# A change to a kernel

A Trainium2 kernel in raw Bass. Each change is traced through the code before it is run; then its result is given, and at the end why.

## The inputs

From the reference program:

~~~python
D_MODEL = 1024
BATCH = 1
SEQ = 512
DEPTH = 2
N_MIXERS = 2
N_META = 16
N_S5_LAYERS = (DEPTH + N_MIXERS - 1) // N_MIXERS
N_ATTN_LAYERS = DEPTH // N_MIXERS
S5_GROUP = 16
S5_GROUPS = D_MODEL // S5_GROUP
S5_STATE = 64
DT_MIN = 1e-3
DT_MAX = 1e-1
DA_HEADS = 8
DA_HEAD_DIM = D_MODEL // DA_HEADS // 2
DA_V_DIM = 2 * DA_HEAD_DIM
ROPE_THETA = 10000.0
Q_BLOCK = 128
D_FF = 256 * ((int(8 * D_MODEL / 3) + 255) // 256)
CONV_WIDTH = 3
EPS = 1e-6
kernel_name = "hybrid_s5_diffattn_convffn"
~~~

The reference program's inputs, by name, type and shape:

~~~text
x: float32 [1, 512, 1024]
meta_tokens: float32 [16, 1024]
norm_mix_gain: float32 [2, 1024]
norm_ffn_gain: float32 [2, 1024]
s5_a_re: float32 [1, 64, 64]
s5_a_im: float32 [1, 64, 64]
s5_log_dt: float32 [1, 64]
s5_b_re: float32 [1, 64, 64, 16]
s5_b_im: float32 [1, 64, 64, 16]
s5_c_re: float32 [1, 64, 16, 64]
s5_c_im: float32 [1, 64, 16, 64]
s5_d: float32 [1, 1024]
s5_w_glu: float32 [1, 1024, 2048]
s5_b_glu: float32 [1, 2048]
attn_w_qkv: float32 [1, 1024, 3072]
attn_lambda: float32 [1, 4, 64]
attn_subln_gain: float32 [1, 128]
attn_w_o: float32 [1, 1024, 1024]
ffn_w_up: float32 [2, 1024, 5632]
ffn_conv_w: float32 [2, 3, 5632]
ffn_conv_b: float32 [2, 5632]
ffn_w_down: float32 [2, 2816, 1024]
final_norm_gain: float32 [1024]
~~~

## The kernel

This version passes the check below. Parts that the changes do not touch are left out, as marked.

~~~python
import math
from contextlib import ExitStack
import numpy as np
import concourse.bass as bass
from concourse import mybir
F32 = mybir.dt.float32
F32R = mybir.dt.float32r
ACT = mybir.ActivationFunctionType
ALU = mybir.AluOpType
AX = mybir.AxisListType
P = 128
D = 1024
CT = D // P
META = 16
SEQ = 512
L = META + SEQ
# ... lines 17 to 21 left out
NK = L // T
BG = P // GC
HEADS, HD = 8, 64
# ... lines 25 to 27 left out
U_GLU, U_UP0, U_DN0, U_QKV, U_WO, U_UP1, U_DN1, U_END = 0, 16, 60, 84, 108, 116, 160, 184
ALL = ((0, 264), (264, 264))
FROM12 = ((12, 258), (270, 258))
FROM16 = ((16, 256), (272, 256))
TILES = ((0, META),) + tuple((META + P * i, P) for i in range(SEQ // P))
NT = len(TILES)
NQ = NT - 1
NS = HEADS * NQ
# ... lines 36 to 43 left out
FREE = 1
def shape_constants():
# ... lines 46 to 54 left out
    inv = (10000.0 ** (-np.arange(half, dtype=np.float32) / np.float32(half))).astype(np.float32)
    ang = (np.arange(L, dtype=np.float32)[None, :] * inv[:, None]).astype(np.float32)
# ... lines 57 to 61 left out
        self.eng, self.sem, self.base, self.k = eng, sem, 0, 0
# ... lines 63 to 72 left out
def build(nc, inp, out):
# ... lines 74 to 76 left out
    with ctx:
        def sem(name):
            return ctx.enter_context(nc.semaphore(name))
# ... lines 80 to 86 left out
        hT = at("hT", [P, CT, L], F32)
        O_HG = top[0]
        hgH = at("hgH", [P, CT, L], F32R)
        hgL = at("hgL", [P, CT, L], F32R)
        O_ACTH = top[0]
        actH = at("actH", [P, FT, L], F32R)
        O_ACTL = top[0]
        actL = at("actL", [P, FT, L], F32R)
# ... lines 95 to 103 left out
        rstd = at("rstd", [P, L], F32)
        acc = at("acc", [P, L], F32)
        sqt = at("sqt", [P, L], F32)
        u = at("u", [P, 2, L + 2], F32)
        cg = at("cg", [P, L], F32)
        cv = at("cv", [P, L], F32)
        vstage = at("vstage", [P, 4, P], F32)
        tiny = at("tiny", [P, 640], F32)
        O_SPARE = top[0]
        cs = at("cs", [P, 2, L], F32, offset=O_SPARE)
        fgain = at("fgain", [P, D], F32, offset=O_SPARE)
        qk = at("qk", [P, 4, L], F32, offset=O_ACTH)
        qk0 = at("qk0", [P, 2 * HEADS, META], F32, offset=O_ACTH + 4 * L)
        O_VTOK = O_ACTH + 4 * L + 2 * HEADS * META
        vtok = at("vtok", [P, NT, D], F32, offset=O_VTOK)
        O_OT = O_VTOK + NT * D
        oH = at("oH", [P, CT, L], F32R, offset=O_OT)
        oL = at("oL", [P, CT, L], F32R, offset=O_OT + CT * L)
        o_att = [O_OT + 2 * CT * L]
        def att(name, shape, dt=F32):
# ... lines 124 to 126 left out
            assert o_att[0] <= O_ACTL + FT * L
            return t
        Pb = att("Pb", [P, 2, L])
        Ab = att("Ab", [P, L])
        AT = att("AT", [P, NT, P])
        Ob = att("Ob", [P, 2, NQ, P])
        On = att("On", [P, NQ, P])
        S0 = att("S0", [META, 2, HEADS, META])
        P0 = att("P0", [META, 2, HEADS, META])
        A0 = att("A0", [META, HEADS, META])
        AT0 = att("AT0", [META, HEADS, META])
        O0 = att("O0", [META, HEADS, P])
        ON0 = att("ON0", [META, HEADS, P])
        f0 = att("f0", [META, 128])
# ... lines 141 to 147 left out
        ident, swap64, swap32, mask = (cst[:, i * P:(i + 1) * P] for i in range(4))
        sgn, nsgn = cst[:, 512:513], cst[:, 513:514]
        ps = ctx.enter_context(nc.psum_tensor("ps", [P, 8, 512], F32))
        def pspan(slot, spans):
            return ps[:, 2 * slot:2 * slot + 2, 0:spans[0][1]]
        def span(ap, spans):
            t0, w = spans[0]
            return ap[:, t0:t0 + 2 * w].rearrange("p (a b) -> p a b", a=2)
# ... lines 156 to 162 left out
            b0, b1 = score_base(i)
            return ps_row[:, b0:2 * b1 - b0].rearrange("p (c k) -> p c k", c=2)[:, :, 0:sum(TILES[i + 1])]
        def probs_at(i):
            return ps[:, 3, 0:(i + 1) * P], (ps[0:META, 3, 256:384], ps[0:META, 3, 256:384],
                                             ps[0:META, 3, 384:512], ps[0:META, 2, 128:256])[i]
        def out_at(i):
            return ps[:, 3, 384:512] if i < 2 else ps[:, 2, 0:P]
        def turned(h):
# ... lines 171 to 178 stand in the diff
        w_used = sem("w_used")
        glu_w = inp["s5_w_glu"]
        qkv_w, wo_w = inp["attn_w_qkv"], inp["attn_w_o"]
        up_w, down_w = inp["ffn_w_up"], inp["ffn_w_down"]
        def cols(mat, c0, r0=0, nk=8):
            return mat[r0:r0 + nk * P, ds(c0, P)].rearrange("(k p) c -> p k c", p=P)
        def load_unit(sp, n, src, slot, nk=8):
            if not isinstance(n, int) or n >= 2:
# ... lines 187 to 193 left out
        def split_lo(pool, n, slot, nk=8):
            pool.wait_ge(w_hi, n + 1)
            nc.gpsimd.tensor_tensor(wL[:, slot, 0:nk], raw[:, slot % 2, 0:nk], wH[:, slot, 0:nk].bitcast(F32),
                                    ALU.subtract).then_inc(w_lo, 1)
        def unit_products(pe, n, slot, bank, xH, xL, spans, kt0, nk, first, last, ready=None):
            pe.wait_ge(w_hi, n + 1)
            pe.wait_ge(w_lo, n + 1)
            for k in range(nk):
# ... lines 202 to 204 left out
                for w, x, s0, s1 in ((wH, xH, True, False), (wH, xL, False, False), (wL, xH, False, True)):
                    for b, (t0, tw) in enumerate(spans):
                        mm = nc.tensor.matmul(ps[:, bank + b, 0:tw], w[:, slot, k, :], x[:, kt, t0:t0 + tw],
                                              start=first and k == 0 and s0,
# ... lines 209 to 219 left out
        regions = [[O_HG, O_ACTH], [O_ACTH + CT * L, O_ACTL], [O_ACTL + CT * L, O_ACTL + FT * L],
                   [O_WH + 2048, O_WH + 4096], [O_WL + 2048, O_WL + 4096], [O_SPARE, END],
                   [O_SCR + 128, O_SCR + 128 + 3 * L + 2 * (L + 2) + 2 * L - 8]]
# ... lines 223 to 277 left out
        inv = tiny[:, 16:24].rearrange("p (i c) -> p i c", c=2)
# ... lines 279 to 296 left out
        dve_seq = sem("dve_seq")
# ... lines 298 to 348 left out
        ta_set = sem("ta_set")
        tb_set = sem("tb_set")
        pw_set = sem("pw_set")
        pr_set = sem("pr_set")
        powers = sem("powers")
        cs_in = sem("cs_in")
        lam_in = sem("lam_in")
        fgain_in = sem("fgain_in")
# ... lines 357 to 362 stand in the diff
        v_set = sem("v_set")
        mask_set = sem("mask_set")
        head_in = sem("head_in")
        first = sem("first")
        sc_ps = sem("sc_ps")
        row_ps = sem("row_ps")
        max_set = sem("max_set")
        probs_set = sem("probs_set")
# ... lines 371 to 373 left out
        o_ps = sem("o_ps")
        o_set = sem("o_set")
        o_sq = sem("o_sq")
# ... lines 377 to 398 left out
        def input_powers(V, link, F, b, t):
# ... lines 400 to 405 left out
            V.tensor_tensor(F[:, :], F[:, :], t, ALU.add).then_inc(f_set, 1)
        block = ctx.enter_context(nc.Block())
        def ffn_loads(sp, l):
            nu, nd = (U_UP0, U_DN0) if l == 0 else (U_UP1, U_DN1)
            with sp.Fori(0, FT // 2) as i:
                for c in range(4):
                    load_unit(sp, i * 4 + (nu + c), cols(up_w[l], i * (2 * P) + ((c % 2) * FF + (c // 2) * P)), c)
            with sp.Fori(0, 2) as i:
# ... lines 414 to 418 left out
        def _(sp):
# ... lines 420 to 447 left out
            with sp.Fori(0, 2) as i:
# ... lines 449 to 457 left out
            sp.dma_start(cs[:, :].rearrange("p a t -> p (a t)"), consts[:, 514:514 + 2 * L]).then_inc(cs_in, 16)
            for n in range(3 * HEADS):
                load_unit(sp, U_QKV + n, cols(qkv_w[0], (n % 3) * D + (n // 3) * P), n % 4)
            with sp.Fori(0, 2) as i:
# ... lines 462 to 469 left out
        def _(pe):
# ... lines 471 to 475 left out
            for i, (src, n) in enumerate(((an[:, 0].rearrange("g a n -> g (a n)"), P),
# ... lines 477 to 479 left out
                mm = nc.tensor.transpose(ps[0:n, 1, i * G:(i + 1) * G], src, ident[0:G, 0:G])
            mm.then_inc(pro_ps, 1)
            pe.wait_ge(s_bn, 32)
            for c in range(GC):
                mm = nc.tensor.transpose(ps[:, 2 + c // 8, (c % 8) * G:(c % 8 + 1) * G],
                                         Bn[:, :, :].rearrange("g a n -> g (a n)")[:, c:2 * D:GC], ident[0:G, 0:G])
            mm.then_inc(pro_ps, 1)
            pe.wait_ge(s_cn, 32)
            for t in range(CT):
                mm = nc.tensor.transpose(ps[:, 4 + t // 4, (t % 4) * P:(t % 4 + 1) * P],
                                         Cn[:, t].rearrange("p a n -> p (a n)"), ident)
            mm.then_inc(pro_ps, 1)
            pe.wait_ge(s_vec, 16 * 8)
            for t, rows in enumerate((P, P, 96, 49)):
                mm = nc.tensor.transpose(ps[:, 0, t * P:t * P + rows], vstage[0:rows, t], ident[0:rows, 0:rows])
# ... lines 495 to 503 left out
            def x_transposes(b, par):
# ... lines 505 to 507 left out
                elif b == 0:
                    pe.wait_ge(pro_act, 3)
                for j in range(T):
                    mm = nc.tensor.transpose(ps[:, j // 4, (j % 4) * NK:(j % 4 + 1) * NK],
                                             xb[:, par, j], ident[0:NK, 0:NK])
# ... lines 513 to 515 left out
            def u_transposes(b, par):
# ... lines 517 to 521 left out
                for g in range(BG):
                    mm = nc.tensor.transpose(ps[:, 4 + g // 4, (g % 4) * NK:(g % 4 + 1) * NK],
                                             xn[:, g].rearrange("k j c -> k (j c)"), ident[0:NK, 0:NK])
                mm.then_inc(u_ps, 1)
                pe.wait_ge(f_set, b + 1)
                for g in range(BG):
                    mm = nc.tensor.transpose(ps[:, 2 + g // 4, (g % 4) * P:(g % 4 + 1) * P],
                                             F[:, g].rearrange("p j c -> p (j c)"), ident)
# ... lines 530 to 564 left out
            def z_transposes(b):
                pe.wait_ge(gelu_set, b + 1)
                for j in range(T):
                    mm = nc.tensor.transpose(ps[:, j // 4, (j % 4) * NK:(j % 4 + 1) * NK],
                                             Z2[:, j], ident[0:NK, 0:NK])
# ... lines 570 to 587 left out
            with pe.Fori(0, 2) as i:
# ... lines 589 to 606 left out
            def glu():
                with pe.Fori(0, 4) as i:
                    for q in range(2):
                        pe.wait_ge(glu_free, i * 2 + q + FREE)
                        for c in range(2):
                            unit_products(pe, i * 4 + 2 * q + c, 2 * q + c, (4, 0)[q] + 2 * c, actH, actL, ALL,
                                          0, 8, True, True, z_ready if c == 0 and q == 0 else None)
            def ffn(l, spans, spans_down):
# ... lines 615 to 629 left out
                with pe.Fori(0, FT // 2 - 1) as i:
# ... lines 631 to 633 left out
                with pe.Fori(0, 2) as i:
# ... lines 635 to 646 left out
                        y_transposes(i * 4, i * 4 + 4, 3)
            def y_transposes(ct, n, m):
                pe.wait_ge(h_new[3], n + FREE)
                free = n - 2 if m else ct
                pe.wait_ge(y_set, free + FREE)
                pe.wait_ge(y_sqs, free * 4 + FREE)
                for t in range(SEQ // P):
                    mm = nc.tensor.transpose(ps[:, m % 2, t * P:(t + 1) * P],
# ... lines 655 to 672 stand in the diff
                        pe.wait_ge(hg_lo[1], k + 1)
                    for w, x, s0, s1 in ((wH, hgH, True, False), (wH, hgL, False, False), (wL, hgH, False, True)):
                        for b, (t0, tw) in enumerate(ALL):
                            mm = nc.tensor.matmul(ps[:, unit_bank(n) + b, 0:tw], w[:, n % 4, k, :], x[:, k, t0:t0 + tw],
                                                  start=k == 0 and s0, stop=k == 7 and s1)
                if k1 == 8:
                    mm.then_inc(w_used, 1)
            def v_transposes(h):
                pe.wait_ge(v_norm, h + 1 + FREE)
                bank = unit_bank(3 * h + 2)
                for t, (t0, tn) in enumerate(TILES):
                    o = ps[0:tn, bank + 1, 0:P] if t == 0 else ps[:, bank, (t - 1) * P:t * P]
                    mm = nc.tensor.transpose(o, vt[:, t0:t0 + tn], ident)
                mm.then_inc(v_turned, 1)
            def scores(n):
# ... lines 688 to 692 left out
                if i == 0:
                    pe.wait_ge(qk_set, 2 * h + 3 + FREE)
                if i == NQ - 1 and h >= 2:
                    pe.wait_ge(o_lo, h - 1 + FREE)
                q, k = qk[:, h % 2], qk[:, 2 + h % 2]
# ... lines 698 to 714 left out
            def turn_head(h):
                pe.wait_ge(on_set, h + 1)
                pe.wait_ge(o_lo, h + FREE)
                if h >= HEADS - 2:
                    pe.wait_ge(probs_set, NS)
                for t in range(NQ):
                    mm = nc.tensor.transpose(turned(h)[:, t * P:(t + 1) * P], On[:, t], ident)
                mm.then_inc(ot_ps, 1)
            def first_scores():
                pe.wait_ge(qk_set, 2 * HEADS + 1 + FREE)
# ... lines 725 to 750 stand in the diff
                q_next, k_next, v_next = 3 * (h + 2), 3 * (h + 1) + 1, 3 * (h + 1) + 2
# ... lines 752 to 757 stand in the diff
                    o = probs_at(i)[1] if t == 0 else probs_at(i)[0][:, (t - 1) * P:t * P]
                    mm = nc.tensor.transpose(o, Ab[:, k0:k0 + kn], ident)
                mm.then_inc(pt_ps, 1)
                if n + 2 < NS:
                    scores(n + 2)
                if i == 0 and h >= 2:
                    turn_head(h - 2)
                if n == NS - 2:
                    turn_head(HEADS - 2)
                if i == 0 and more:
                    unit_part(k_next, 0, 4)
                elif i == 1 and more:
                    unit_part(v_next, 0, 3)
                elif i == 2 and more:
                    unit_part(v_next, 5, 7)
                elif i == 3 and more_q:
                    unit_part(q_next, 1, 5)
                if n == NS - NQ:
                    first_turned()
                if n == NS - NQ + 2:
                    first_back()
                if i == 0:
                    pe.wait_ge(v_set, h + 1 + FREE)
                pe.wait_ge(at_set, n + 1)
                for t in (*range(1, i + 2), 0):
                    kn = TILES[t][1]
                    mm = nc.tensor.matmul(out_at(i), AT[0:kn, t, :], vtok[0:kn, t, h * P:(h + 1) * P],
                                          start=t == 1, stop=t == 0)
                mm.then_inc(o_ps, 1)
                if i == 0 and more:
                    unit_part(k_next, 4, 8)
                elif i == 1 and more:
                    unit_part(v_next, 3, 5)
                elif i == 2 and more:
                    unit_part(v_next, 7, 8)
                    if more_q:
                        unit_part(q_next, 0, 1)
                elif i == 3 and more:
                    v_transposes(h + 1)
                    if more_q:
                        unit_part(q_next, 5, 8)
                if n == NS - NQ - 2:
                    first_scores()
                if n == NS - NQ:
                    first_output()
            def qkv_attention():
                unit_part(0, 0, 8)
# ... lines 805 to 816 stand in the diff
                def ready(kt):
                    if kt == 0:
                        pe.wait_ge(first, 13)
                    if kt == HEADS - 1:
                        turn_head(HEADS - 1)
                    pe.wait_ge(o_hi, kt + 1)
                    pe.wait_ge(o_lo, kt + 1 + FREE)
                for n in range(CT):
                    if n >= 4:
                        pe.wait_ge(h_new[2], n - 3 + FREE)
                    unit_products(pe, U_WO + n, n % 4, 2 * ((n + 2) % 4), oH, oL, ALL, 0, 8, True, True,
# ... lines 828 to 830 left out
            ffn(0, ALL, ALL)
# ... lines 832 to 835 left out
        def _(act):
            for s in (v_set, y_sqs):
# ... lines 838 to 954 left out
            with act.Fori(0, 2) as i:
# ... lines 956 to 964 left out
            def glu():
# ... lines 966 to 968 left out
                with act.Fori(0, 4) as i:
                    for q in range(2):
# ... lines 971 to 975 left out
                        nc.scalar.activation(span(cg, ALL), gate, ACT.Sigmoid,
                                             bias=PV[:, ds(i * 2 + (B_GLU + 8 + q), 1)]).then_inc(glu_sig, 1)
                        round_hg(0, i * 2 + q, i * 2 + (GAIN_FFN + q), (0, i * 2 + (q + 1)))
            def root(i):
                act.wait_ge(stat_ps[i], 1)
                nc.scalar.activation(span(sqt, ALL), ps[:, STAT[i]:STAT[i] + 2, 0:264], ACT.Sqrt, bias=eps_col,
                                     scale=1.0 / D).then_inc(stat_sqrt[i], 1)
            def ffn(l, spans, t0):
                nu, nd = (U_UP0, U_DN0) if l == 0 else (U_UP1, U_DN1)
                root(2 * l)
                with act.Fori(0, FT // 2) as i:
                    for q in range(2):
# ... lines 988 to 990 left out
                        nc.scalar.activation(cg[:, t0:], cg[:, t0:], ACT.Silu).then_inc(silu_set[l], 1)
                        act.wait_ge(act_set[l], i * 2 + (q + 1))
                        nc.scalar.activation(actH[:, ds(i * 2 + q, 1), t0:], cg[:, t0:].unsqueeze(1),
                                             ACT.Copy).then_inc(act_hi[l], 1)
                if l == 0:
                    with act.Fori(0, 2) as i:
# ... lines 997 to 1011 left out
            def out_squares(n):
                act.wait_ge(y_set, n + 1 + FREE)
                for t in range(SEQ // P):
                    if n + t:
                        act.wait_ge(y_sqs, 4 * n + t + FREE)
                    ins = nc.scalar.activation(ysq[:, :], ps[:, n % 2, t * P:(t + 1) * P], ACT.Square,
                                               accum_out=ysum[:, 4 * n + t:4 * n + t + 1])
                    ins.then_inc(y_sqs, 1)
# ... lines 1020 to 1029 stand in the diff
                split_hi(act, U_QKV + n + 4, n % 4, (U_QKV + n + 4) // 2)
            def v_out(h):
                act.wait_ge(v_turned, h + 1 + FREE)
                b = unit_bank(3 * h + 2)
                o = slice(h * P, (h + 1) * P)
                nc.scalar.activation(vtok[:, 1:NT, o], ps[:, b].rearrange("p (t c) -> p t c", c=P), ACT.Copy)
                nc.scalar.activation(vtok[0:META, 0:1, o], ps[0:META, b + 1:b + 2, 0:P], ACT.Copy).then_inc(v_set, 1)
            def exponentials(n):
                i = n % NQ
                act.wait_ge(max_set, n + 1)
                nk = sum(TILES[i + 1])
                for c in range(2):
                    ins = nc.scalar.activation(Pb[:, c, 0:nk], score_row(i, c), ACT.Exp, bias=nm[:, c:c + 1],
                                               scale=SCALE, accum_out=esum[:, c:c + 1])
                ins.then_inc(probs_set, 1)
            def attend(h, i):
                n = h * NQ + i
                more = h + 1 < HEADS
                if i < 2 and more:
                    rope_swap(3 * (h + 1) + i)
# ... lines 1050 to 1061 stand in the diff
                if n == NS - NQ + 1:
                    act.wait_ge(first, 8)
                    nc.scalar.activation(rt0, sq0, ACT.Sqrt, bias=eps_col[0:META], scale=1.0 / P).then_inc(first, 1)
                if n == NS - NQ + 2:
                    act.wait_ge(first, 11)
                    nc.scalar.activation(oH[:, :, 0:META], first_row, ACT.Copy, scale=sub_gain).then_inc(first, 1)
                act.wait_ge(o_set, n + 1)
                if n:
# ... lines 1070 to 1075 stand in the diff
                    v_out(h + 1)
            def head_root(h):
                act.wait_ge(o_sq, (h + 1) * NQ)
                nc.scalar.activation(hrt, hsq[h % 2], ACT.Sqrt, bias=eps_col, scale=1.0 / P).then_inc(sub_root, 1)
            def head_out(h):
                act.wait_ge(ot_ps, h + 1 + FREE)
                nc.scalar.activation(oH[:, h, META:L], turned(h), ACT.Copy, scale=sub_gain).then_inc(o_hi, 1)
            def qkv_attention():
                root(1)
                act.wait_ge(w_used, U_QKV)
                nc.scalar.activation(identB[:, :], ident, ACT.Copy)
                nc.scalar.activation(maskB[:, :], mask, ACT.Copy).then_inc(mask_set, 1)
                rope_swap(0)
                split_next(0)
# ... lines 1090 to 1097 stand in the diff
                act.wait_ge(qk_set, 2 * HEADS + 1 + FREE)
                act.dma_start(fgain[:, :], inp["final_norm_gain"].unsqueeze(0).broadcast_to([P, D])).then_inc(fgain_in, 16)
                head_root(HEADS - 1)
                head_out(HEADS - 1)
            def out_projection():
                with act.Fori(0, 2) as i:
                    for m in range(4):
                        split_hi(act, i * 4 + (U_WO + 4 + m), m, i * 2 + (U_WO // 2 + 2 + m // 2))
                        round_hg(2, i * 4 + m, i * 4 + (GAIN_FFN + 8 + m), (2, i * 4 + (m + 1)))
            glu()
            ffn(0, ALL, 0)
# ... lines 1109 to 1112 left out
            ffn(1, FROM12, META)
        @block.vector
        def _(dve):
            V = nc.vector
            link = Chain(dve, dve_seq)
            def cmul(e, lk, o, a, b, t):
# ... lines 1119 to 1123 left out
                lk(e.tensor_tensor(o[1], t[2], t[3], ALU.add))
            for s in (glu_free, *up_free, *h_new, qk_set, v_norm, o_lo, y_set):
# ... lines 1126 to 1138 left out
            link(V.tensor_scalar(sm[:, 12], sm[:, 11], 1.0 / TWO_PI, MAGIC, ALU.mult, ALU.add))
            link(V.tensor_scalar(sm[:, 13], sm[:, 12], MAGIC, None, ALU.subtract))
            link(V.scalar_tensor_tensor(sm[:, 14], sm[:, 13], -PI_A, sm[:, 11], ALU.mult, ALU.add))
            link(V.scalar_tensor_tensor(sm[:, 15], sm[:, 13], -PI_B, sm[:, 14], ALU.mult, ALU.add))
            link(V.scalar_tensor_tensor(sm[:, 14], sm[:, 13], -PI_C, sm[:, 15], ALU.mult, ALU.add))
            link(V.tensor_scalar(sm[:, 10], sm[:, 14], PI_MAX, -PI_MAX, ALU.min, ALU.max))
            link(V.scalar_tensor_tensor(sm[:, 15], sm[:, 10], -1.0, sm[:, 10], ALU.mult, ALU.max))
            V.tensor_scalar(sm[:, 6], sm[:, 15], -1.0, math.pi / 2, ALU.mult, ALU.add).then_inc(pro_dve_a, 1)
# ... lines 1147 to 1161 left out
            V.tensor_tensor(sm[:, 21], sm[:, 18], sm[:, 19], ALU.add)
# ... lines 1163 to 1167 left out
            V.tensor_tensor(sm[:, 27], sm[:, 22], sm[:, 23], ALU.add)
# ... lines 1169 to 1178 left out
            V.tensor_tensor(Bst[:, :, :], sc[0], sc[1], ALU.add)
# ... lines 1180 to 1185 left out
            V.tensor_scalar(ssq[:, 1], ssq[:, 0], 1.0 / D, EPS, ALU.mult, ALU.add).then_inc(x_ssq, 1)
# ... lines 1187 to 1207 left out
            def output_powers(b, par):
# ... lines 1209 to 1215 left out
                ins = V.tensor_tensor(e, e, t, ALU.add)
                ins.then_inc(e_set, 1)
                dve.wait_ge(e_set, b + 1)
            def rotation(b, par):
# ... lines 1220 to 1229 left out
                link(V.tensor_tensor(o, o, t, ALU.add))
            def kernel_diagonal(b):
# ... lines 1232 to 1234 left out
                link(V.tensor_tensor(d, ident[0:GC, 0:GC].unsqueeze(1).broadcast_to([GC, BG, GC]),
                                     dT[:, ds(b * BG, BG)].unsqueeze(2).broadcast_to([GC, BG, GC]), ALU.mult))
                V.tensor_tensor(k0, k0, d, ALU.add).then_inc(kp_set, 1)
# ... lines 1238 to 1242 left out
            def scan(b, par):
# ... lines 1244 to 1251 left out
                V.tensor_tensor_scan(flat(zst[:, :, :]), flat(R[:, :, :]), flat(zin[:, :, :]), 0.0,
                                     ALU.mult, ALU.add).then_inc(z_scanned, 1)
                dve.wait_ge(z_scanned, b + 1)
            def states(b, par):
# ... lines 1256 to 1260 left out
                V.tensor_tensor(Sst[:, :, :], rt1[:, :, :], rt2[:, :, :], ALU.add).then_inc(s_set, 1)
# ... lines 1262 to 1291 left out
            with dve.Fori(0, 2) as i:
# ... lines 1293 to 1303 left out
            def glu():
                dve.wait_ge(pv_set, 1)
                V.memset(acc[:, :], 0.0).then_inc(glu_free, 1)
                with dve.Fori(0, 4) as i:
                    for q in range(2):
                        p = i * 2 + q
                        dve.wait_ge(glu_sig, p + 1)
                        V.scalar_tensor_tensor(span(cv, ALL), ps[:, (4, 0)[q]:(4, 0)[q] + 2, 0:264],
                                               PV[:, ds(i * 2 + (B_GLU + q), 1)], span(cg, ALL),
                                               ALU.add, ALU.mult).then_inc(glu_free, 1)
                        dve.wait_ge(glu_free, p + 2 + FREE)
                        V.tensor_tensor(hT[:, ds(p, 1)], hT[:, ds(p, 1)], cv[:, :].unsqueeze(1),
                                        ALU.add).then_inc(h_new[0], 1)
                        split_gain(0, p, i * 2 + (GAIN_FFN + q), p + 1)
            def ffn(l, spans, spans_down, t0):
# ... lines 1319 to 1322 left out
                V.reciprocal(rstd[:, :], sqt[:, :]).then_inc(up_free[l], 1)
                dve.wait_ge(up_free[l], 1 + FREE)
                uin = [span(u[:, c, 2:2 + L], spans) for c in range(2)]
                c = (cg, cv)
                col = lambda i, k: PV[:, ds(i * 2 + k, 1)]
                with dve.Fori(0, FT // 2) as i:
                    link.enter(i, 6)
                    for q in range(2):
                        dve.wait_ge(w_used, i * 4 + (nu + 2 * q + 2))
                        V.tensor_tensor(uin[0], pspan(2 * (1 - q), spans), span(rstd, spans), ALU.mult)
                        V.tensor_tensor(uin[1], pspan(2 * (1 - q) + 1, spans), span(rstd, spans),
                                        ALU.mult).then_inc(up_free[l], 1)
                        dve.wait_ge(up_free[l], i * 2 + (q + 2) + FREE)
                        for k in range(2):
                            ins = V.tensor_scalar(c[k][:, t0:], u[:, k, 2 + t0:2 + L],
                                                  col(i, CONV_W + (3 * l + 2) * 2 * FT + k * FT + q),
                                                  col(i, CONV_B + l * 2 * FT + k * FT + q), ALU.mult, ALU.add)
                        link(ins)
                        for j in (1, 0):
                            for k in range(2):
                                ins = V.scalar_tensor_tensor(c[k][:, t0:], u[:, k, t0 + j:L + j],
                                                             col(i, CONV_W + (3 * l + j) * 2 * FT + k * FT + q),
                                                             c[k][:, t0:], ALU.mult, ALU.add)
# ... lines 1346 to 1349 left out
                        V.tensor_tensor(cg[:, t0:], cg[:, t0:], cv[:, t0:], ALU.mult).then_inc(act_set[l], 1)
                        dve.wait_ge(act_hi[l], i * 2 + (q + 1))
                        V.tensor_tensor(actL[:, ds(i * 2 + q, 1), t0:], cg[:, t0:].unsqueeze(1),
                                        actH[:, ds(i * 2 + q, 1), t0:].bitcast(F32), ALU.subtract).then_inc(act_lo[l], 1)
                link.leave(FT // 2)
                if l == 0:
                    with dve.Fori(0, 2) as i:
# ... lines 1357 to 1359 left out
                else:
                    with dve.Fori(0, 2) as i:
                        link.enter(i, 0)
                        for m in range(4):
# ... lines 1364 to 1369 left out
                            h = span(hT[:, ds(n, 1)].rearrange("p a t -> p (a t)"), spans_down)
                            V.tensor_tensor((cg, cv)[m % 2][:, 0:SEQ].rearrange("p (a b) -> p a b", a=2), h,
                                            pspan(2 + m % 2, spans_down), ALU.add).then_inc(h_new[3], 1)
# ... lines 1373 to 1377 left out
                    V.tensor_reduce(ytot, ysum.rearrange("p (n t) -> p t n", t=4), AX.X, ALU.add).then_inc(y_set, 1)
# ... lines 1379 to 1382 left out
                        V.tensor_scalar(ytok[:, t], ytok[:, t], yinv[:, t:t + 1], None, ALU.mult).then_inc(y_out, 1)
            def y_turned(n, m):
                if m == 0:
                    dve.wait_ge(fgain_in, 16)
                dve.wait_ge(yt_ps, n + 1 + FREE)
                V.tensor_tensor(ytok[:, :, ds(n * P, P)], ps[:, m % 2].rearrange("p (t c) -> p t c", c=P),
                                fgain[:, ds(n * P, P)].unsqueeze(1).broadcast_to([P, SEQ // P, P]),
                                ALU.mult).then_inc(y_set, 1)
# ... lines 1391 to 1400 stand in the diff
                V.tensor_tensor(span(vt, ALL), pspan(unit_bank(3 * h + 2) // 2, ALL), span(rstd, ALL),
                                ALU.mult).then_inc(v_norm, 1)
            def maxima(n):
                dve.wait_ge(sc_ps, n + 1)
                link(V.tensor_reduce(mx, score_rows(n % NQ), AX.X, ALU.max))
                V.tensor_scalar(nm, mx, -SCALE, None, ALU.mult).then_inc(max_set, 1)
            def difference(n):
                i = n % NQ
# ... lines 1409 to 1412 left out
                link(V.reciprocal(inv[:, i], esum))
                link(V.tensor_scalar(ratio, esum[:, 0:1], inv[:, i, 1:2], nlam, ALU.mult, ALU.mult))
                V.scalar_tensor_tensor(Ab[:, 0:nk], Pb[:, 1, 0:nk], ratio, Pb[:, 0, 0:nk],
                                       ALU.mult, ALU.add).then_inc(diff_set, 1)
                dve.wait_ge(diff_set, n + 1)
            def attend(h, i):
                n = h * NQ + i
                dve.wait_ge(pt_ps, n + 1)
                if n:
                    dve.wait_ge(o_ps, n)
                V.tensor_copy(AT[:, 1:i + 2], probs_at(i)[0].rearrange("p (t q) -> p t q", q=P))
                V.tensor_copy(AT[0:META, 0], probs_at(i)[1]).then_inc(at_set, 1)
                if n + 1 < NS:
                    difference(n + 1)
                if i < 2 and h + 1 < HEADS:
                    rope(3 * (h + 1) + i)
                if i == 3 and h + 1 < HEADS:
                    norm_v(h + 1)
                if n == NS - NQ - 1:
                    first_centred()
                if n == NS - NQ + 1:
# ... lines 1434 to 1449 stand in the diff
                    first_copied()
                if n == NS - NQ + 1:
                    first_norm()
                if n == NS - NQ + 2:
                    first_rest()
            def head_norm(h):
                dve.wait_ge(sub_root, h + 1)
                dve.wait_ge(o_set, (h + 1) * NQ)
                dve.wait_ge(ot_ps, h + FREE)
                link(V.reciprocal(hinv, hrt))
                V.tensor_tensor(On[:, :], Ob[:, h % 2], hinv.unsqueeze(2).broadcast_to([P, NQ, P]),
                                ALU.mult).then_inc(on_set, 1)
                dve.wait_ge(on_set, h + 1)
            def head_rest(h):
                dve.wait_ge(o_hi, h + 1)
                V.scalar_tensor_tensor(oL[:, h, META:L], turned(h), sub_gain, oH[:, h, META:L].bitcast(F32),
                                       ALU.mult, ALU.subtract).then_inc(o_lo, 1)
            def over(t, n):
# ... lines 1468 to 1474 stand in the diff
                dve.wait_ge(first, 3)
                link(V.tensor_reduce(sum0, P0[:, :], AX.X, ALU.add))
                link(V.reciprocal(inv0, sum0))
                link(V.tensor_tensor(ratio0, sum0[:, 0], inv0[:, 1], ALU.mult))
                link(V.tensor_scalar(ratio0, ratio0, nlam[0:META], None, ALU.mult))
                link(V.tensor_tensor(A0[:, :], P0[:, 1], over(ratio0, META), ALU.mult))
# ... lines 1481 to 1491 stand in the diff
            def first_norm():
                dve.wait_ge(first, 9)
                link(V.reciprocal(rinv0, rt0))
                V.tensor_tensor(ON0[:, :], O0[:, :], over(rinv0, P), ALU.mult).then_inc(first, 1)
            def first_rest():
                dve.wait_ge(first, 12)
                V.scalar_tensor_tensor(oL[:, :, 0:META], first_row, sub_gain, oH[:, :, 0:META].bitcast(F32),
                                       ALU.mult, ALU.subtract).then_inc(first, 1)
            def qkv_attention():
                dve.wait_ge(stat_sqrt[1], 1)
                dve.wait_ge(cs_in, 16)
                link(V.reciprocal(rstd[:, :], sqt[:, :]))
                V.tensor_tensor(cs[:, :], cs[:, :], rstd[:, :].unsqueeze(1).broadcast_to([P, 2, L]),
                                ALU.mult).then_inc(qk_set, 1)
                dve.wait_ge(qk_set, 1 + FREE)
# ... lines 1507 to 1510 left out
                rope(0)
                rope(1)
# ... lines 1513 to 1516 left out
                for n in range(NS):
                    attend(n // NQ, n % NQ)
                head_norm(HEADS - 1)
                head_rest(HEADS - 1)
            def out_projection():
                with dve.Fori(0, 2) as i:
                    for m in range(4):
                        n = i * 4 + m
                        dve.wait_ge(w_used, n + (U_WO + 1))
                        V.tensor_tensor(span(hT[:, ds(n, 1)].rearrange("p a t -> p (a t)"), ALL),
                                        span(hT[:, ds(n, 1)].rearrange("p a t -> p (a t)"), ALL),
                                        pspan((m + 2) % 4, ALL), ALU.add).then_inc(h_new[2], 1)
                        split_gain(2, n, i * 4 + (GAIN_FFN + 8 + m), n + 1)
            def add_down(l, ct, used, m, spans):
                dve.wait_ge(w_used, used)
                h = span(hT[:, ds(ct, 1)].rearrange("p a t -> p (a t)"), spans)
                V.tensor_tensor(h, h, pspan(2 + m % 2, spans), ALU.add).then_inc(h_new[1 + 2 * l], 1)
            glu()
            ffn(0, ALL, ALL, 0)
# ... lines 1536 to 1539 left out
            V.tensor_reduce(lam_s, t, AX.X, ALU.add).then_inc(lam_sum, 1)
            qkv_attention()
            out_projection()
            ffn(1, FROM12, FROM16, META)
        @block.gpsimd
        def _(pool):
            V = nc.gpsimd
            link = Chain(pool, pool_seq)
            def cmul(o, a, b, t):
# ... lines 1549 to 1553 left out
                link(V.tensor_tensor(o[1], t[2], t[3], ALU.add))
# ... lines 1555 to 1557 left out
            for k in range(9):
# ... lines 1559 to 1562 left out
                ins = V.tensor_tensor(pw[:, 2 * k + 1], tp[1][:, 0:G], tp[1][:, 0:G], ALU.add)
# ... lines 1564 to 1597 left out
            with pool.Fori(0, 3) as i:
# ... lines 1599 to 1605 left out
            for n in range(2):
                split_lo(pool, n, n)
            def square(i, ct, n):
                pool.wait_ge(h_new[i], n + FREE)
                link(V.tensor_tensor(sqt[:, :].unsqueeze(1), hT[:, ds(ct, 1)], hT[:, ds(ct, 1)], ALU.mult))
                V.tensor_tensor(acc[:, :], acc[:, :], sqt[:, :], ALU.add).then_inc(sq_sum[i], 1)
                pool.wait_ge(sq_sum[i], n)
            def glu():
                for n in (2, 3):
                    split_lo(pool, n, n)
                pool.wait_ge(glu_free, 1 + FREE)
                with pool.Fori(0, 4) as i:
                    link.enter(i, 2)
                    for q in range(2):
                        for c in range(2):
                            split_lo(pool, i * 4 + (4 + 2 * q + c), 2 * q + c)
                        square(0, i * 2 + q, i * 2 + (q + 1))
                link.leave(4)
            def ffn(l):
# ... lines 1625 to 1627 left out
                with pool.Fori(0, FT // 2) as i:
                    for c in range(4):
                        split_lo(pool, i * 4 + (nu + 4 + c), c)
                if l == 0:
                    with pool.Fori(0, 2) as i:
                        link.enter(i, 4)
                        for m in range(4):
                            for kc in range(3):
                                c = 3 * m + kc
                                split_lo(pool, i * 12 + (nd + 4 + c), c % 4, (8, 8, 6)[(c + 4) % 3] if c < 8 else 8)
                            square(1, i * 4 + m, i * 4 + (m + 1))
                    link.leave(2)
                if l == 1:
                    for c in range(20):
                        split_lo(pool, nd + 4 + c, c % 4, (8, 8, 6)[(c + 4) % 3])
# ... lines 1643 to 1653 stand in the diff
                    for m in range(4):
                        split_lo(pool, i * 4 + (U_WO + 4 + m), m)
                        square(2, i * 4 + m, i * 4 + (m + 1))
                link.leave(2)
            glu()
            ffn(0)
            qkv()
            out_projection()
# ... lines 1662 to 1676 left out
~~~

## The check

Each version is built for the chip and then run in the instruction-level simulator with its race detector on. The run must end, and the outputs must be finite and agree with the reference within bounds. A version can fail by a data race, a semaphore race, a deadlock, NaN or inf, wrong values, a read of memory that it has not written, or a refusal by the build. The simulator fills memory that was never written with NaN and refuses most reads of bytes that still belong to an earlier tile. The race detector takes semaphore waits and drains, with what follows from them, as order. Queue order serves between TensorE's matmuls and transposes, except in the row-tile case below; on another engine it does not order a compute instruction's write after an earlier compute instruction's read, whatever the distance. It also counts as data races, when nothing orders them, two engines on one PSUM bank and 32-partition quadrant, reads included; two matmuls from different row tiles of one tiling mode into one bank and quadrant; and two Pool instructions in which different Q7 cores both read or both write the same 16 partitions, the cores being counted from each operand's start partition. A wait on an engine's compute instruction covers its earlier compute instructions. Most reads of SBUF or PSUM bytes last written under another tensor's name are refused, padding included.

## Change 1, to the kernel above

~~~diff
--- before.py
+++ after.py
@@ -171,8 +171,9 @@
             return ps[:, 2 if h < HEADS - 2 else h - (HEADS - 2)]
         vt = u[:, 0, 2:2 + L]
         def unit_bank(n):
-            return 4 + 2 * (n % 2)
-        first_row = ps[:, 7, 0:HEADS * META].rearrange("p (h q) -> p h q", q=META)
+            return 2 if n == 2 else 4 + 2 * ((n + (n > 2)) % 2)
+        rope_at = (cv[:, :], cg[:, :]), (sqt[:, :], u[:, 1, 2:2 + L])
+        first_row = ps[:, 5, 0:HEADS * META].rearrange("p (h q) -> p h q", q=META)
         raw_in = [sem(f"raw_in{i}") for i in range(2)]
         w_hi = sem("w_hi")
         w_lo = sem("w_lo")
@@ -357,6 +358,7 @@
         lam_sum = sem("lam_sum")
         lam_exp = sem("lam_exp")
         rope_sw = sem("rope_sw")
+        rope_ps = sem("rope_ps")
         qk_set = sem("qk_set")
         v_norm = sem("v_norm")
         v_turned = sem("v_turned")
@@ -655,18 +657,17 @@
                                              (cg, cv)[m % 2][:, t * P:(t + 1) * P], ident)
                 mm.then_inc(yt_ps, 1)
             def unit_part(n, k0, k1):
-                head, j = n // 3, n % 3
                 if k0 == 0:
                     pe.wait_ge(w_hi, U_QKV + n + 1)
                     pe.wait_ge(w_lo, U_QKV + n + 1)
                     if n < 2:
                         pe.wait_ge(h_new[1], CT - 1 + n + FREE)
-                    elif j == 0:
-                        pe.wait_ge(qk_set, 2 * head + 1 + FREE)
-                    elif j == 1:
-                        pe.wait_ge(v_set, head + FREE)
-                    else:
-                        pe.wait_ge(qk_set, 2 * head + 2 + FREE)
+                    elif n > 2:
+                        old = n - 3 if n < 5 else n - 2
+                        if old % 3 < 2:
+                            pe.wait_ge(rope_ps, 2 * (old // 3) + old % 3 + 1)
+                        else:
+                            pe.wait_ge(v_set, old // 3 + 1 + FREE)
                 for k in range(k0, k1):
                     if n == 0:
                         pe.wait_ge(hg_hi[1], k + 1)
@@ -725,26 +726,26 @@
                 for h in range(HEADS):
                     for c in range(2):
                         half = slice(HD * c, HD * c + HD)
-                        o = ps[0:META, 4 + c, h * META:(h + 1) * META]
+                        o = ps[0:META, 6 + c, h * META:(h + 1) * META]
                         nc.tensor.matmul(o, qk0[half, h], qk0[half, HEADS + h], start=True, stop=False)
                         mm = nc.tensor.matmul(o, identB[:, 0:META], maskB[:, 0:META], start=False, stop=True)
                 mm.then_inc(first, 1)
             def first_turned():
                 pe.wait_ge(first, 4)
                 for h in range(HEADS):
-                    mm = nc.tensor.transpose(ps[0:META, 5, h * META:(h + 1) * META], A0[:, h],
+                    mm = nc.tensor.transpose(ps[0:META, 7, h * META:(h + 1) * META], A0[:, h],
                                              ident[0:META, 0:META])
                 mm.then_inc(first, 1)
             def first_output():
                 pe.wait_ge(first, 6)
                 for h in range(HEADS):
-                    mm = nc.tensor.matmul(ps[0:META, 6 + h // 4, (h % 4) * P:(h % 4 + 1) * P], AT0[:, h],
+                    mm = nc.tensor.matmul(ps[0:META, 4 + h // 4, (h % 4) * P:(h % 4 + 1) * P], AT0[:, h],
                                           vtok[0:META, 0, h * P:(h + 1) * P], start=True, stop=True)
                 mm.then_inc(first, 1)
             def first_back():
                 pe.wait_ge(first, 10)
                 for h in range(HEADS):
-                    mm = nc.tensor.transpose(ps[:, 7, h * META:(h + 1) * META], ON0[:, h], ident[0:META, 0:META])
+                    mm = nc.tensor.transpose(ps[:, 5, h * META:(h + 1) * META], ON0[:, h], ident[0:META, 0:META])
                 mm.then_inc(first, 1)
             def attend(h, i):
                 n = h * NQ + i
@@ -752,6 +753,8 @@
                 more, more_q = h + 1 < HEADS, h + 2 < HEADS
                 if n:
                     pe.wait_ge(o_set, n)
+                else:
+                    pe.wait_ge(v_set, 1 + FREE)
                 pe.wait_ge(diff_set, n + 1)
                 for t in (*range(1, i + 2), 0):
                     k0, kn = TILES[t]
@@ -805,12 +808,13 @@
                 stat_products(1)
                 unit_part(1, 0, 8)
                 unit_part(2, 0, 8)
+                unit_part(3, 0, 4)
+                v_transposes(0)
                 pe.wait_ge(mask_set, 1)
                 scores(0)
-                unit_part(3, 0, 4)
-                v_transposes(0)
+                unit_part(3, 4, 6)
                 scores(1)
-                unit_part(3, 4, 8)
+                unit_part(3, 6, 8)
                 for n in range(NS):
                     attend(n // NQ, n % NQ)
             def out_projection():
@@ -1020,10 +1024,12 @@
             def rope_swap(n):
                 r = 2 * (n // 3) + n % 3
                 act.wait_ge(w_used, U_QKV + n + 1)
-                act.wait_ge(qk_set, r + 1 + FREE)
+                if r >= 2:
+                    act.wait_ge(qk_set, r + FREE)
+                turned_half = rope_at[r % 2][1]
                 for q in range(4):
                     p = 32 * (q ^ 1)
-                    ins = nc.scalar.activation(span(cg[32 * q:32 * q + 32], ALL),
+                    ins = nc.scalar.activation(span(turned_half[32 * q:32 * q + 32], ALL),
                                                ps[p:p + 32, unit_bank(n):unit_bank(n) + 2, 0:264], ACT.Copy)
                 ins.then_inc(rope_sw, 1)
             def split_next(n):
@@ -1050,12 +1056,6 @@
                     split_next(3 * (h + 1) + i)
                 if n + 2 < NS:
                     exponentials(n + 2)
-                if i == 0 and h:
-                    head_root(h - 1)
-                if i == 0 and h >= 2:
-                    head_out(h - 2)
-                if n == NS - 2:
-                    head_out(HEADS - 2)
                 if n == NS - NQ - 1:
                     act.wait_ge(first, 2)
                     nc.scalar.activation(P0[:, :], S0[:, :], ACT.Exp, scale=SCALE).then_inc(first, 1)
@@ -1070,6 +1070,12 @@
                     act.wait_ge(o_sq, n)
                 nc.scalar.activation(osq[:, :], Ob[:, h % 2, i], ACT.Square,
                                      accum_out=hsq[h % 2][:, i:i + 1]).then_inc(o_sq, 1)
+                if i == 0 and h >= 2:
+                    head_out(h - 2)
+                if n == NS - 2:
+                    head_out(HEADS - 2)
+                if i == 0 and h:
+                    head_root(h - 1)
                 if i == 2 and more:
                     split_next(3 * (h + 1) + 2)
                 if i == 3 and more:
@@ -1090,8 +1096,8 @@
                 rope_swap(1)
                 split_next(1)
                 split_next(2)
+                v_out(0)
                 exponentials(0)
-                v_out(0)
                 exponentials(1)
                 for n in range(NS):
                     attend(n // NQ, n % NQ)
@@ -1391,10 +1397,8 @@
             def rope(n):
                 h, j = n // 3, n % 3
                 dve.wait_ge(rope_sw, 2 * h + j + 1)
-                V.tensor_tensor(span(cv, ALL), pspan(unit_bank(n) // 2, ALL), span(cs[:, 0], ALL), ALU.mult)
-                link(V.tensor_tensor(cg[:, :], cg[:, :], cs[:, 1], ALU.mult))
-                V.tensor_tensor(qk[:, 2 * j + h % 2], cv[:, :], cg[:, :], ALU.add)
-                V.tensor_tensor(qk0[:, j * HEADS + h], cv[:, 0:META], cg[:, 0:META], ALU.add).then_inc(qk_set, 1)
+                V.tensor_tensor(span(rope_at[j][0], ALL), pspan(unit_bank(n) // 2, ALL), span(cs[:, 0], ALL),
+                                ALU.mult).then_inc(rope_ps, 1)
             def norm_v(h):
                 dve.wait_ge(w_used, U_QKV + 3 * h + 3)
                 dve.wait_ge(v_turned, h + FREE)
@@ -1434,16 +1438,16 @@
                     first_squares()
                 if n + 2 < NS:
                     maxima(n + 2)
+                dve.wait_ge(o_ps, n + 1)
+                if n:
+                    dve.wait_ge(o_sq, n)
+                V.tensor_scalar(Ob[:, h % 2, i], out_at(i), inv[:, i, 0:1], None, ALU.mult).then_inc(o_set, 1)
                 if i == 1 and h:
                     head_norm(h - 1)
                 if i == 0 and h >= 2:
                     head_rest(h - 2)
                 if n == NS - 2:
                     head_rest(HEADS - 2)
-                dve.wait_ge(o_ps, n + 1)
-                if n:
-                    dve.wait_ge(o_sq, n)
-                V.tensor_scalar(Ob[:, h % 2, i], out_at(i), inv[:, i, 0:1], None, ALU.mult).then_inc(o_set, 1)
                 if n == NS - NQ - 1:
                     first_difference()
                 if n == NS - NQ:
@@ -1468,7 +1472,7 @@
                 return t.unsqueeze(len(t.shape)).broadcast_to([*t.shape, n])
             def first_centred():
                 dve.wait_ge(first, 1)
-                s0 = ps[0:META, 4:6, 0:HEADS * META].rearrange("p c (h k) -> p c h k", k=META)
+                s0 = ps[0:META, 6:8, 0:HEADS * META].rearrange("p c (h k) -> p c h k", k=META)
                 link(V.tensor_reduce(mx0, s0, AX.X, ALU.max))
                 V.tensor_tensor(S0[:, :], s0, over(mx0, META), ALU.subtract).then_inc(first, 1)
             def first_difference():
@@ -1481,11 +1485,11 @@
                 V.tensor_tensor(A0[:, :], A0[:, :], P0[:, 0], ALU.add).then_inc(first, 1)
             def first_copied():
                 dve.wait_ge(first, 5)
-                V.tensor_copy(AT0[:, :], ps[0:META, 5, 0:HEADS * META]
+                V.tensor_copy(AT0[:, :], ps[0:META, 7, 0:HEADS * META]
                               .rearrange("p (h q) -> p h q", q=META)).then_inc(first, 1)
             def first_squares():
                 dve.wait_ge(first, 7)
-                o = ps[0:META, 6:8].rearrange("p a (h c) -> p (a h) c", c=P)
+                o = ps[0:META, 4:6].rearrange("p a (h c) -> p (a h) c", c=P)
                 link(V.tensor_tensor(O0[:, :], o, over(inv0[:, 0], P), ALU.mult))
                 link(V.tensor_tensor(ON0[:, :], O0[:, :], O0[:, :], ALU.mult))
                 V.tensor_reduce(sq0, ON0[:, :], AX.X, ALU.add).then_inc(first, 1)
@@ -1643,11 +1647,22 @@
             def clear_sum(i):
                 pool.wait_ge(stat_ps[i], 1)
                 link(V.memset(acc[:, :], 0.0))
+            def rope(n):
+                h, j = n // 3, n % 3
+                straight, turned_half = rope_at[j]
+                pool.wait_ge(rope_ps, 2 * h + j + 1)
+                link(V.tensor_tensor(turned_half, turned_half, cs[:, 1], ALU.mult))
+                V.tensor_tensor(qk[:, 2 * j + h % 2], straight, turned_half, ALU.add)
+                V.tensor_tensor(qk0[:, j * HEADS + h], straight[:, 0:META], turned_half[:, 0:META],
+                                ALU.add).then_inc(qk_set, 1)
             def qkv():
                 clear_sum(1)
-                with pool.Fori(0, 6) as i:
-                    for c in range(4):
-                        split_lo(pool, i * 4 + (U_QKV + 4 + c), c)
+                for n in range(3 * HEADS):
+                    if n < 2:
+                        rope(n)
+                    split_lo(pool, U_QKV + 4 + n, n % 4)
+                    if n >= 2 and n % 3 < 2:
+                        rope(n)
             def out_projection():
                 with pool.Fori(0, 2) as i:
                     link.enter(i, 4)
~~~

### Trace

1. Hunks in order.
- `unit_bank`: unit 2 takes banks 2-3; later units alternate 4 and 6. `rope_at` names (cv, cg) for q and (sqt, u[:,1]) for k. `first_row` goes to bank 5.
- New semaphore `rope_ps`.
- `unit_part`: bank-reuse waits are now on `rope_ps` or `v_set`.
- `first_*` on PE: banks 4/5 and 6/7 change places.
- PE `attend(0,0)` gains a `v_set` wait; the PE preamble puts `v_transposes(0)` before `scores(0)`.
- ACT: `rope_swap` writes `rope_at[r % 2][1]` with a looser wait; `head_out` and `head_root` move after the square; `v_out(0)` moves before `exponentials(0)`.
- DVE: `rope` keeps only the PSUM multiply; `head_norm` and `head_rest` move after the Ob write; first_* banks follow.
- Pool: new `rope`; `qkv` is unrolled.

2. Banks. Units 0 to 8 give 4, 6, 2, 4, 6, 4, 6, 4, 6. Does each wait name the previous holder? Unit 3: old=0, `rope_ps`≥1. Unit 4: old=1, ≥2. Unit 5 (bank 4): old=3, ≥3. Unit 6: old=4, ≥4. Unit 7: old=5, `v_set`≥2+FREE, so `v_out(1)`. Unit 8: old=6, ≥5. Unit 23: bank 4, old=21, `rope_ps`≥15. Every holder matches. The ACT reader of the bank is covered too, since DVE's rope waits `rope_sw` before `rope_ps` rises; that also keeps the two engines off one bank.

3. Unit 2 in banks 2-3 has only w_hi/w_lo waits. The up products of ffn(0) in banks 0-3 were read by DVE before the adds that raise `h_new[1]`, which units 0 and 1 wait on earlier in PE order. The first-layer `STAT[1]` bank is set in a left-out line, so whether `root(1)` reads bank 2 cannot be checked. After unit 2, bank 3 is next written by the probability transposes in `attend(0,0)`, and `pe.wait_ge(v_set, 1 + FREE)` covers ACT's read. Do `scores(0)` or `scores(1)` touch bank 2? The `o_lo` wait guards only i==NQ-1 against `turned` in bank 2, which suggests only i=3 reaches it; the base table is left out. `scores(3)` comes in `attend(0,1)`, after the v_set wait.

4. Rope buffers. `rope_swap(r)` waits `qk_set` ≥ r+FREE for r≥2. The count is FREE initially, one for cs, then one per rope; so r=2 means one rope done, rope 0, the last user of cv/cg. r=3 means two done, which frees sqt/u[:,1]; r=15 likewise means 14 done. DVE's write of the straight half follows `rope_sw`, hence follows that same wait. For r<2 no qk_set wait remains: cg and u[:,1] were last touched in ffn(0), and `act.wait_ge(w_used, U_QKV+n+1)` follows PE's `h_new[1]` wait, which follows DVE's conv loop. For sqt, DVE's reciprocal is linked, and DVE waits `qk_set` 1+FREE before rope.

5. Are two incrementers of `qk_set` a semaphore race? DVE's two increments end before it waits `qk_set, 1 + FREE`; `rope_ps` rises later, and Pool waits on it. Pool alone adds afterwards, in order, so counts are unambiguous.

6. Pool `rope` operands are all SBUF F32 starting at partition 0, so the core split agrees. `link` stands between the product and its two readers. cs was scaled before `rope_ps`. qk reuse: for head h+1, DVE's rope follows its `pt_ps` wait in `attend(h,i)`, after all PE scores of head h-1. qk0 regions are per head. u[:,1,2:] leaves padding columns 0-1 alone. fgain over cs waits all 16 ropes by `2 * HEADS + 1 + FREE`. Later `square(2)` writes sqt only after `h_new[2]`, which follows attention.

7. Pool order against deadlock. n=0: rope(0), split 4 (needs ACT `split_next(0)`); n=1: rope(1), split 5; n=2: split 6; n=3: split 7, rope(3); n=4: split 8, rope(4). PE `scores(4)` in `attend(0,2)` needs four ropes: rope(4) needs unit 4, finished in PE (0,0), ACT's swap and split in (0,1), and DVE's (0,1). None needs PE (0,2). Last: rope(22) needs split U_WO+2 from ACT (6,1); `first_scores` at n=26 (h=6, i=2) waits for it after PE's (6,1) work. No cycle. Splits stay 24 in the same order as before.

8. Preamble. PE: units 0, 1, 2, half of 3, `v_transposes(0)`, `scores(0)`. It waits `v_norm` from `norm_v(0)`. If DVE ran `maxima(0)` before `norm_v(0)`, each would wait on the other: maxima needs `sc_ps` from scores now behind the transposes. DVE's lines between `rope(1)` and the attend loop are left out and untouched; their order decides this and cannot be seen. If `norm_v(0)` is first, the chain runs: w_used of unit 2, v_norm, transposes, `v_out(0)`, scores, maxima, exponentials. ACT's `split_next(2)` before `v_out(0)` needs only early units.

9. Moved head work. ACT (h,0): square, `head_out(h-2)`, then `head_root(h-1)`, which needs o_sq≥4h, already met. DVE (h,0): Ob, then `head_rest(h-2)`, which waits o_hi. DVE (h,1): Ob, then `head_norm(h-1)`. PE `scores` of i=3 in (h,1) waits o_lo h-1+FREE: it needs head_rest in DVE (h,0) and head_out in ACT (h,0), which need nothing from PE (h,0) past its `o_ps`. `turn_head(h-2)` needs on_set h-1 from DVE (h-1,1) and o_lo h-2+FREE from DVE (h-1,0). At n=30 `turn_head(6)` needs head_norm(6) from n=29. No cycle. hrt's rewrite is now behind `o_set` 4h+1, later than head_norm(h-2); hsq's parity reuse is ordered through sub_root, head_norm and later o_set.

10. First rows. Scores go into 6-7 after unit 22's rope (all qk_set). `first_turned` bank 7 waits first≥4, after DVE read s0. `first_output` banks 4-5 at n=28 come after (7,0)'s `v_set` 8+FREE, so v 23 has been read. `first_back` bank 5 waits 10, after the squares' reads. Order 1 to 13: PE 26, DVE 27, ACT 27, DVE 27, PE 28, DVE 28, PE 28, DVE 29, ACT 29, DVE 29, PE 30, ACT 30, DVE 30; moved head work adds no reverse dependency. The output projection begins in bank 4 behind `first` 13.

11. Weighing. Every printed chain closes. The riskiest new access is unit 2 and its transposes in banks 2-3, closed toward attention by `pe.wait_ge(v_set, 1 + FREE)`; next comes ACT's looser write into the rope halves, closed by `qk_set, r + FREE`. DVE's preamble order (a deadlock if maxima is first), `STAT[1]` and the score base table rest on unseen lines. No printed line shows a fault in any of these, so the forecast is a pass.

Verdict before the run: it passes the check (chance of passing: 73 in 100).

### Result

The version passed the check. It also gave the right result on a Trainium2 chip.

## Why change 1 passed

A near version failed with a data race:

~~~text
PsumBankConflict: PSUM bank conflict (core 0): PE WRITE(ps) and the earlier DVE READ(ps) both use PSUM bank 5, partitions 0-31, and nothing orders them: the earlier instruction is DVE instruction #785 and engine PE is only synchronized with DVE instructions through #784.
Prior Instruction I-9123 : DVE TensorReduce wait:S[first]>=1 out=[dt.float32@f0_86_set:[[128, 16], [1, 16]]] in=[dt.float32@ps_set+2048:[[4096, 16], [512, 2], [16, 8], [1, 16]]] op=AluOpType.max axis=AxisListType.X  update:S[dve_seq]++1
[cut]
~~~

From that version to this one (the hunks that bear on the fault; 5 others are left out):

~~~diff
--- before.py
+++ after.py
@@ -727,5 +727,5 @@
                     for c in range(2):
                         half = slice(HD * c, HD * c + HD)
-                        o = ps[0:META, 4 + c, h * META:(h + 1) * META]
+                        o = ps[0:META, 6 + c, h * META:(h + 1) * META]
                         nc.tensor.matmul(o, qk0[half, h], qk0[half, HEADS + h], start=True, stop=False)
                         mm = nc.tensor.matmul(o, identB[:, 0:META], maskB[:, 0:META], start=False, stop=True)
@@ -1473,5 +1473,5 @@
             def first_centred():
                 dve.wait_ge(first, 1)
-                s0 = ps[0:META, 4:6, 0:HEADS * META].rearrange("p c (h k) -> p c h k", k=META)
+                s0 = ps[0:META, 6:8, 0:HEADS * META].rearrange("p c (h k) -> p c h k", k=META)
                 link(V.tensor_reduce(mx0, s0, AX.X, ALU.max))
                 V.tensor_tensor(S0[:, :], s0, over(mx0, META), ALU.subtract).then_inc(first, 1)
~~~

The easiest place to break was the first-rows scores, because the new `unit_bank` reverses the bank parity after unit 2. Unit 23, head 7's V, now sits in banks 4-5; unit 22 sits in 6-7. `first_scores` runs at n = 26, right after unit 23's last products, and `v_transposes(7)` follows at n = 27 into banks 4-5.

This version writes the scores to `6 + c` and reads them from `6:8`. Unit 22 was already consumed there: `pe.wait_ge(qk_set, 2 * HEADS + 1 + FREE)` covers its rope. Banks 4-5 are reused by `first_output` at n = 28, behind `v_set` at 8 + FREE, so after `v_out(7)`.

The near version kept `4 + c` and `4:6`. Its message names DVE #785, the max reduction of `first_centred`, against a PE write to bank 5, partitions 0-31. The PE side is likely `v_transposes(7)`, whose t = 0 output is `ps[0:tn, bank + 1, 0:P]`. It waits only for `v_norm`, raised by `norm_v(7)`, which DVE issues just before `first_centred`; that fits "only synchronized with DVE instructions through #784".

The deciding rule comes from the message, and the Trainium skill's PSUM page agrees: two engines on one bank and quadrant need ordering, reads included. In the kernel before the change, unit 23 was in bank 6, so scores in 4-5 were safe.

The trace in hindsight. The forecast was right. Step 10 decided it: scores in banks 6-7 after unit 22's rope, and banks 4-5 only after V unit 23 was read. It did not mention that `v_transposes(7)` writes 4-5 while the scores are live, the near version's likely pair.

Step 3 is false in "bank 3 is next written by the probability transposes": `v_transposes(0)` writes bank 3 earlier, at t = 0, since `unit_bank(2)` is 2. That write waits for `v_norm`.

Step 8 rested on left-out DVE lines and step 3 on `STAT[1]` and a guess about the score base. The pass settles that the preamble does not deadlock and that the detector finds no conflict on bank 2 in this run.

To carry over. When a change alters which PSUM bank a rotating unit uses, recompute the last units' banks and check every fixed-bank user that overlaps them in time, including writes issued while its data is still being read.
